# A change to a kernel

A Trainium2 kernel in raw Bass. Each change is traced through the code before it is run; then its result is given, and at the end why.

## The inputs

From the reference program:

~~~python
D_MODEL = 1024
BATCH = 1
SEQ = 1024
DEPTH = 1
DEC_BATCH = 1
DEC_SEQ = 32
PAST_LEN = 256
CHUNK = 64
MEM_LEN = 256
HG_HEADS = 4
HG_DIM = 128
HG_WIDTH = HG_HEADS * HG_DIM
FX_HEADS = 8
FX_DIM = 64
FX_WIDTH = FX_HEADS * FX_DIM
MIX_WIDTH = HG_WIDTH + FX_WIDTH
IN_COLS = 4 * HG_WIDTH + 3 * FX_WIDTH + FX_HEADS
Q_BLOCK = 128
XA_HEADS = 4
XA_DIM = D_MODEL // XA_HEADS
N_GROUPS = 4
EXPERTS_PER_GROUP = 8
N_EXPERTS = N_GROUPS * EXPERTS_PER_GROUP
TOP_K = 2
D_EXPERT = 512
ROW_BLOCK = 128
LN_EPS = 1e-5
RMS_EPS = 1e-6
DN_ALPHA = (2 * DEPTH) ** 0.25
DN_BETA = (8 * DEPTH) ** -0.25
kernel_name = 'hymba_style_hgrn2_fox_hmoe_stream_step'
F32 = jnp.float32
~~~

The reference program's inputs, by name, type and shape:

~~~text
x_prompt: float32 [1, 1024, 1024]
x_sample: float32 [1, 32, 1024]
cache_fox_k: float32 [1, 1, 256, 8, 64]
cache_fox_v: float32 [1, 1, 256, 8, 64]
cache_fox_logf: float32 [1, 1, 256, 8]
state_hgrn: float32 [1, 1, 4, 128, 128]
cache_mem_k: float32 [1, 1, 256, 4, 256]
cache_mem_v: float32 [1, 1, 256, 4, 256]
mem_prompt: float32 [1, 256, 1024]
w_in: float32 [1, 1024, 3592]
fox_fbias: float32 [1, 8]
hgrn_lb: float32 [2, 512]
hgrn_norm_g: float32 [1, 512]
w_out: float32 [1, 1024, 1024]
ln1_g: float32 [1, 1024]
ln1_b: float32 [1, 1024]
xa_wq: float32 [1, 1024, 1024]
xa_wk: float32 [1, 1024, 1024]
xa_wv: float32 [1, 1024, 1024]
xa_wo: float32 [1, 1024, 1024]
ln2_g: float32 [1, 1024]
ln2_b: float32 [1, 1024]
moe_w_group: float32 [1, 1024, 4]
moe_b_group: float32 [1, 4]
moe_w_expert: float32 [1, 1024, 32]
moe_b_expert: float32 [1, 32]
moe_w_gate: float32 [1, 32, 1024, 512]
moe_w_up: float32 [1, 32, 1024, 512]
moe_w_down: float32 [1, 32, 512, 1024]
ln3_g: float32 [1, 1024]
ln3_b: float32 [1, 1024]
~~~

## The kernel

This version passes the check below. Parts that the changes do not touch are left out, as marked.

~~~python
import numpy as np
import concourse.bass as bass
from concourse import mybir
from contextlib import ExitStack
F32 = mybir.dt.float32
I32 = mybir.dt.int32
U32 = mybir.dt.uint32
ALU = mybir.AluOpType
ACT = mybir.ActivationFunctionType
AX = mybir.AxisListType
P = 128
D = 1024
KD = D // P
SEQ, DEC = 1024, 32
T = SEQ + DEC
NT = (T + P - 1) // P
PAST, MEM = 256, 256
HH, HD = 4, 128
FH, FD = 8, 64
# ... lines 20 to 22 left out
DE = 512
KE = DE // P
# ... lines 25 to 27 left out
NB = NE + NOVER
ALPHA = 2.0 ** 0.25
LN_EPS, RMS_EPS = 1e-5, 1e-6
BANK = 512
# ... lines 32 to 35 left out
THIRD = T // 3
TQ = T // 4
C_HG, C_FX = HH * HD, FH * FD
def rows_of(t):
    return P if t < NT - 1 else DEC
def cols_of(t):
    return slice(t * P, t * P + rows_of(t))
def build(nc, io):
    ctx = ExitStack()
    with ctx:
        def sem(name):
            return ctx.enter_context(nc.semaphore(name))
# ... lines 48 to 56 left out
        ones = const(P)
        causal_add = const(P)
        keep_le = const(P)
        before = const(P)
# ... lines 61 to 68 left out
        lb = const(HH)
        lb1 = const(HH)
        gain = const(HH)
        nmax = const(4)
        rsum = const(4 * FH).rearrange("p (a h) -> p a h", h=FH)
        rinv = const(2 * FH).rearrange("p (a h) -> p a h", h=FH)
        ebend = const(HH * NT).rearrange("p (h c) -> p h c", c=NT)
# ... lines 76 to 91 left out
        eps_rms = const(1)
# ... lines 93 to 95 left out
        XT, W, MIX = 0, KD * T, KD * T + 8192
        R = MIX + KD * T
        def at(a, n):
            assert a + n <= ARENA, (a, n)
            return arena[:, a:a + n]
        def view(_at, names, **n):
            size = 1
            for v in n.values():
                size *= v
            return at(_at, size).rearrange(f"p ({names}) -> p {names}", **n)
        xT = view(XT, "k t", k=KD, t=T)
        wslot = [view(W + 4096 * s, "k n", k=KD, n=512) for s in range(2)]
        wrows = view(W, "k n", k=KD, n=D)
        mixT = view(MIX, "k t", k=KD, t=T)
        x_in = view(R, "t n", t=NT, n=D)
        qa = view(R, "h t", h=FH, t=T)
        fv = view(R + 8448, "t n", t=NT, n=C_FX)
# ... lines 113 to 118 left out
        fk = view(MIX, "t n", t=NT, n=C_FX)
# ... lines 120 to 122 left out
        small = MIX + 4608 + 3 * T
        lfc = at(small, PAST)
        dc = at(small + PAST, PAST)
# ... lines 126 to 140 stand in the diff
        mkT = view(R + 13312, "g j m", g=2, j=8, m=MEM)
        mvv = view(R + 17408, "g t n", g=2, t=2, n=D)
        x_res = view(R + 21504, "a n", a=2, n=D)
# ... lines 144 to 199 left out
        scrap = at(R + 9216, D)
        TAIL = [NT - 1] + list(range(NT - 1))
        psum = ctx.enter_context(nc.psum_tensor("psum", [P, 8 * BANK], F32))
# ... lines 203 to 209 stand in the diff
        cache_loaded = sem("cache_loaded")
        consts_ready = sem("consts_ready")
        pool_chain, dve_chain, act_chain = sem("pool_chain"), sem("dve_chain"), sem("act_chain")
# ... lines 213 to 220 left out
        f_ready, f_logged, b_ready = (sem(n) for n in ("f_ready", "f_logged", "b_ready"))
        k_ready = sem("k_ready")
        g_exped = sem("g_exped")
        arg_in_ready, arg_mid_ready, arg_end_ready = (sem(n) for n in ("arg_in_ready", "arg_mid_ready", "arg_end_ready"))
        arg_in_taken, exp_done = sem("arg_in_taken"), sem("exp_done")
        hA_dve, hA_pool = sem("hA_dve"), sem("hA_pool")
        state_in = [sem(f"state_in{i}") for i in range(2)]
        state_out = [sem(f"state_out{i}") for i in range(2)]
# ... lines 229 to 234 stand in the diff
        mem_rows_loaded, mem_loaded, mem_out = sem("mem_rows_loaded"), sem("mem_loaded"), sem("mem_out")
        xmax_ready, xexp_ready, xp_ready = sem("xmax_ready"), sem("xexp_ready"), sem("xp_ready")
# ... lines 237 to 251 left out
        fin_ready, mean_ready, centered = sem("fin_ready"), sem("mean_ready"), sem("centered")
        def banked(ps):
# ... lines 254 to 260 stand in the diff
                if b in bank_last:
                    _, _, c, n = jobs[bank_last[b]]
                    need[c] = max(need.get(c, 0), n + 1)
            for c, n in need.items():
                pe.wait_ge(evac[c], n)
            if consumer is not None:
                enter_job(key, banks, consumer)
            return psum[:, banks[0] * BANK:(banks[-1] + 1) * BANK]
        def enter_job(key, banks, consumer):
            assert key not in jobs
            jobs[key] = (len(jobs) + 1, banks, consumer, taken[consumer])
            taken[consumer] += 1
            for b in banks:
                bank_last[b] = key
        def filled(eng, key):
            n, banks, _, _ = jobs[key]
            eng.wait_ge(pe_done, n)
            return psum[:, banks[0] * BANK:(banks[-1] + 1) * BANK]
        def wait_count(eng, s, n):
            if not (isinstance(n, int) and n == 0):
                eng.wait_ge(s, n)
# ... lines 282 to 288 stand in the diff
            used[c] += 1
            ins.then_inc(evac[c], 1)
        def chain_of(eng, s):
            n = [0]
            def link(ins):
                n[0] += 1
                ins.then_inc(s, 1)
                eng.wait_ge(s, n[0])
# ... lines 297 to 299 left out
        off = {n: i * 512 for i, n in enumerate(("zq", "zf", "zi", "zg", "fq", "fk", "fv", "ff"))}
        def halves(w):
            v = w.rearrange("(k p) n -> p k n", p=P)
# ... lines 303 to 312 stand in the diff
            return W_ORDER.index(name) % 2
        def weights(eng, name):
            n = W_ORDER.index(name)
            eng.wait_ge(w_loaded[n % 2], 16 * (n // 2 + 1))
            return wslot[n % 2]
# ... lines 318 to 320 left out
        FOX_FIRST = [0, 5 * FH]
        FV_LATE = [1, NT - 1, 2, 3, 4, 5, 6, 7]
# ... lines 323 to 325 left out
        def key_blocks(i, h):
            if i < NT - 1:
                return [(ka[0:KX, h, j * P:(j + 1) * P], fv[:, j, h * FD:(h + 1) * FD], P) for j in range(i + 1)]
            return [(kac[0:KX, h, j * P:(j + 1) * P], fvc[:, j, h * FD:(h + 1) * FD], P) for j in range(2)] + \
                [(ka[0:KX, h, SEQ:T], fv[0:DEC, NT - 1, h * FD:(h + 1) * FD], DEC)]
# ... lines 331 to 336 stand in the diff
        def _(pe):
            mm = nc.tensor.matmul
# ... lines 339 to 341 left out
            def columns(key, banks, consumer, lhs, rhs):
                ps = free_banks(pe, key, banks, consumer)
                for k in range(KD):
                    for c in range(3):
                        last = mm(ps[:, c * BANK:c * BANK + THIRD], lhs(k), rhs[:, k, c * THIRD:(c + 1) * THIRD],
                                  start=(k == 0), stop=(k == KD - 1))
                last.then_inc(pe_done, 1)
            def rows(key, banks, consumer, lhs, rhs, n, width=512):
                ps = free_banks(pe, key, banks, consumer)
                q = width // 4
                for k in range(KD):
                    if n == DEC:
                        for j in range(4):
                            last = mm(ps[DEC * j:DEC * j + DEC, 0:q], lhs(k), rhs(k)[:, q * j:q * j + q],
                                      start=(k == 0), stop=(k == KD - 1))
                        continue
                    for c in range(width // 512):
                        last = mm(ps[0:n, c * 512:(c + 1) * 512], lhs(k), rhs(k)[:, c * 512:(c + 1) * 512],
                                  start=(k == 0), stop=(k == KD - 1))
                last.then_inc(pe_done, 1)
# ... lines 362 to 415 left out
            ring = [0]
            def values_quarter(t, quarter):
                key, n = ("FV", t), rows_of(t)
                bank = 3 if t != FV_LATE[-1] else 7
# ... lines 420 to 432 left out
            for p, (tiles, nbuf, banks, lag) in enumerate(FOX):
                steps = [(i, h) for i in tiles for h in range(FH)]
                for s in range(len(steps) + lag + 3):
# ... lines 436 to 465 left out
                    if 0 <= u < len(steps):
# ... lines 467 to 474 left out
                        bank = 6 + (FOX_FIRST[p] + u) // FH % 2
# ... lines 476 to 484 left out
                    if u >= 0 and u % FH == 0:
                        i, k = tiles[u // FH], FOX_FIRST[p] // FH + u // FH
                        pe.wait_ge(fo_ready, k + 1)
                        ps = free_banks(pe, ("OT", i), [4 + ring[0] % 2], "act")
                        ring[0] += 1
# ... lines 490 to 513 stand in the diff
                    o = c * P
# ... lines 515 to 535 stand in the diff
                    h, c = HG[s - 2]
# ... lines 537 to 543 stand in the diff
                        pe.wait_ge(state_in[h % 2], 16 * (h // 2 + 1))
                    elif c > 0:
                        emptied(pe, ("DS", s - 3))
# ... lines 547 to 555 stand in the diff
                    a = src[0:n, k:D:KD] if strided else src[0:n, k * P:(k + 1) * P]
                    last = turn(ps[:, k * P:k * P + n], a)
# ... lines 558 to 580 left out
            pe.wait_ge(hg_ready, HH)
# ... lines 582 to 616 left out
            ring = [0]
# ... lines 618 to 783 left out
        def _(sp):
            with nc.allow_non_contiguous_dma(reason="small parameters by column"):
                sp.dma_start(x_in[:, 0, :], io["x_prompt"][0, 0:P, :]).then_inc(x_loaded[0], 16)
                sp.dma_start(wslot[0], w_p[:, :, off["fk"]:off["fk"] + 512]).then_inc(w_loaded[0], 16)
# ... lines 788 to 804 left out
                sp.dma_start(wslot[1], w_p[:, :, off["fq"]:off["fq"] + 512]).then_inc(w_loaded[1], 16)
# ... lines 806 to 809 left out
            def load(name):
                n = W_ORDER.index(name)
                prev = W_LAST[W_ORDER[n - 2]]
                sp.wait_ge(pe_done, jobs[prev][0])
                if name[0:2] in ("wo", "xo"):
                    h = int(name[2])
                    src = halves(io["w_out"][0] if name[0:2] == "wo" else io["xa_wo"][0])[h]
                    dst = wrows[:, 4 * h:4 * h + 4, :]
                elif name[0] == "w":
                    src, dst = colhalf(io["xa_" + name[0:2]][0], int(name[2])), wslot[n % 2]
                else:
                    src, dst = w_p[:, :, off[name]:off[name] + 512], wslot[n % 2]
                sp.dma_start(dst, src).then_inc(w_loaded[n % 2], 16)
            load("fv")
            emptied(sp, ("FK", NT - 1))
            sp.dma_start(io["fox_k_p"].rearrange("(t p) n -> p t n", p=P), fk[:, 0:8, :]).then_inc(fk_out, 16)
            sp.dma_start(io["fox_k_s"], fk[0:DEC, 8, :]).then_inc(fk_out, 16)
            sp.wait_ge(ones_rows, 3)
            sp.wait_ge(decay_ready, 1)
            emptied(sp, ("XT", NT - 1, 1))
            emptied(sp, ("XT", NT - 1, 0))
# ... lines 831 to 867 stand in the diff
            for t in range(NT):
                if t >= 2:
                    emptied(sp, ("YO", t - 2))
# ... lines 871 to 873 left out
            sp.wait_ge(pe_done, jobs[("YO", NT - 1)][0])
# ... lines 875 to 896 left out
            sp.wait_ge(pe_done, jobs[("XS", NT - 1)][0])
            sp.dma_start(wd[1], down_w[1]).then_inc(wd_in[1], 16)
            x2_out(NT - 2)
            sp.wait_ge(pe_done, jobs[("XO", NT - 1)][0])
            sp.dma_start(gu[0][:, 0], gate_w[0]).then_inc(wg_in[0], 16)
            sp.wait_ge(pe_done, jobs[("YX", NT - 1)][0])
# ... lines 903 to 906 left out
            sp.wait_ge(pe_done, jobs[("RT", NT - 1)][0])
# ... lines 908 to 964 left out
        def _(act):
            A = nc.scalar.activation
            link = chain_of(act, act_chain)
            def copy_job(key, out, src):
                take(A(out, src, ACT.Copy), key)
# ... lines 970 to 985 left out
            A(lbr[:, :, :], lbr[:, :, :], ACT.Exp).then_inc(lb_exped, 1)
            act.wait_ge(ff_nabs, 1)
            A(ffe[0:FH, :], ffe[0:FH, :], ACT.Exp).then_inc(ff_exped, 1)
            act.wait_ge(ff_exped, 1)
            A(ffe[0:FH, :], ffe[0:FH, :], ACT.Ln, bias=1.0).then_inc(ff_logged, 1)
# ... lines 991 to 1001 left out
            for p, (tiles, nbuf, _, lag) in enumerate(FOX):
                steps = [(i, h) for i in tiles for h in range(FH)]
                for s in range(len(steps) + lag + 3):
                    if s < len(steps):
# ... lines 1006 to 1008 left out
                        if s >= nbuf:
                            key = ("PT", p, s - nbuf, 1)
                            act.wait_ge(pe_done, jobs[key if key in jobs else ("PT", p, s - nbuf, 0)][0])
# ... lines 1012 to 1022 left out
                    if u >= 0 and u % FH == 0:
                        i = tiles[u // FH]
                        ps = filled(act, ("OT", i)).rearrange("p (b t) -> p b t", t=P)
                        if p == 0 and u == 0:
# ... lines 1027 to 1073 stand in the diff
                if 0 <= s - 2 < len(HG):
# ... lines 1075 to 1090 stand in the diff
                A(rstd[0:n, u % 2:u % 2 + 1], lnv[0:n, u % 2:u % 2 + 1], ACT.Exp, scale=-0.5).then_inc(rstd_ready, 1)
            for i in range(2):
                act.wait_ge(state_out[i], 32 * HH // 2)
# ... lines 1094 to 1111 left out
            for s in range(NT + 3):
                if s < NT:
# ... lines 1114 to 1116 left out
                    if s >= 2:
                        act.wait_ge(pe_done, jobs[("XPT", s - 2)][0])
                    for h in range(XH):
                        last = A(xp[0:n, s % 2, h, :], ps[0:n, h * MEM:(h + 1) * MEM], ACT.Exp, scale=XD ** -0.5,
                                 bias=xmx[0:n, s % 2, h:h + 1], accum_out=xsm[0:n, s % 2, h:h + 1])
# ... lines 1122 to 1135 left out
            A(gl, gl, ACT.Exp).then_inc(route_exped, 1)
            A(vals[:, 4, :], vals[:, 4, :], ACT.Exp).then_inc(route_exped, 1)
# ... lines 1138 to 1215 left out
        def _(dve):
            V = nc.vector
            link = chain_of(dve, dve_chain)
            TS, TT, STT = V.tensor_scalar, V.tensor_tensor, V.scalar_tensor_tensor
            def copy_job(key, out, src):
                take(V.tensor_copy(out, src), key)
            def copy_rows(key, out, n):
                ps = filled(dve, key)
                if n == DEC:
                    for j in range(4):
                        last = V.tensor_copy(out[:, j * P:(j + 1) * P], ps[DEC * j:DEC * j + DEC, 0:P])
                    take(last, key)
                else:
                    copy_job(key, out, ps[0:n, :])
# ... lines 1230 to 1254 left out
            dve.wait_ge(evac["dve"], jobs[("LC",)][3] + 1)
# ... lines 1256 to 1263 left out
            TS(ffe[0:FH, :], ffz[0:FH, :], -1.0, None, ALU.mult).then_inc(decay_ready, 1)
# ... lines 1265 to 1269 left out
            for p, (tiles, nbuf, _, lag) in enumerate(FOX):
                steps = [(i, h) for i in tiles for h in range(FH)]
                for s in range(len(steps) + lag + 3):
# ... lines 1273 to 1295 left out
                    if 0 <= u < len(steps) and u % FH == 0:
# ... lines 1297 to 1302 left out
                        if k >= 2:
                            before_last = (FOX[0][0] + FOX[1][0])[k - 2]
                            dve.wait_ge(pe_done, jobs[("OT", before_last)][0])
                        take(TT(fo[0:nq, k % 2, :].rearrange("p (h d) -> p h d", d=FD), ps[0:nq, :, :],
# ... lines 1307 to 1333 stand in the diff
                TT(o[:, :, 64:P], b[:, :, 64:P], mid, ALU.subtract).then_inc(arg_mid_ready, 1)
            def clamp_arg(h):
                dve.wait_ge(arg_in_taken, h + 1)
                a = hA[h % 2][:, Q_IN, :]
# ... lines 1338 to 1343 stand in the diff
                    q = hq[:, h, 0:SEQ].rearrange("p (c l) -> p c l", l=P)[:, :, 64:P]
                    TT(o, o, q, ALU.mult)
                elif piece == 1:
# ... lines 1347 to 1372 stand in the diff
                    ps = filled(dve, ("SC", s))
                    if n == P:
# ... lines 1375 to 1378 left out
                if 0 <= s - 1 < len(HG):
# ... lines 1380 to 1382 left out
                    if c == 0:
                        if h >= 2:
                            dve.wait_ge(state_out[h % 2], 32 * (h // 2))
                        take(V.tensor_copy(S[:, 1, :], ps[:, 0:P]), ("DS", s - 1))
                    elif c < NT - 1:
                        dve.wait_ge(evac["dve"], jobs[("DS", s - 2)][3] + 1)
                        take(STT(S[:, c + 1, :], S[:, c, :], ebend[:, h, c:c + 1], ps[:, 0:P], ALU.mult, ALU.add), ("DS", s - 1))
# ... lines 1390 to 1408 stand in the diff
                ps = filled(dve, key)
                if n == DEC:
# ... lines 1411 to 1416 left out
                dve.wait_ge(evac["dve"], jobs[key][3] + 1)
                norm(u, t, ln_par[:, par, :], ln_par[:, par + 1, :])
            def norm(u, t, g, b):
# ... lines 1420 to 1425 left out
                STT(y, y, meanvar[0:n, u % 2, 0:1], g[0:n, :], ALU.subtract, ALU.mult).then_inc(normed, 1)
                dve.wait_ge(normed, u + 1)
                dve.wait_ge(rstd_ready, u + 1)
                STT(y, y, rstd[0:n, u % 2:u % 2 + 1], b[0:n, :], ALU.mult, ALU.add).then_inc(ln_ready, 1)
# ... lines 1430 to 1442 left out
            v, a, _, mask = big
# ... lines 1444 to 1625 left out
            def spilled(j, b, turn_n):
# ... lines 1627 to 1635 left out
                for a in range(NS):
                    n, s_a = 12 * j + 4 * NE + 4 * a, sg[:, a, :]
                    gate, up = (psum[:, (3 * b + a) * BANK + m * P:(3 * b + a) * BANK + m * P + P] for m in range(2))
# ... lines 1639 to 1658 left out
            for u in range(NT + 2):
                if u < NT:
# ... lines 1661 to 1670 left out
                    STT(y, y, ALPHA, pair, ALU.mult, ALU.add).then_inc(sum_ready, 1)
# ... lines 1672 to 1685 left out
        def _(pool):
            Q = nc.gpsimd
            link = chain_of(pool, pool_chain)
            Q.memset(zeros, 0.0).then_inc(zeros_ready, 1)
# ... lines 1690 to 1700 left out
            Q.memset(eps_rms, RMS_EPS).then_inc(consts_ready, 1)
# ... lines 1702 to 1707 left out
            Q.tensor_copy(keep_int, keep_le).then_inc(consts_ready, 1)
            pool.wait_ge(consts_ready, 2)
            Q.memset(ka[FD:KX, :, :], 1.0).then_inc(ones_rows, 1)
            Q.memset(kac[FD:KX, :, :], 1.0).then_inc(ones_rows, 1)
            pool.wait_ge(pe_done, jobs[("XT", NT - 1, 1)][0])
            Q.memset(qa[FD:KX, :, :], 1.0).then_inc(ones_rows, 1)
# ... lines 1714 to 1727 stand in the diff
                    .then_inc(arg_in_taken, 1)
                Q.tensor_tensor(H[:, K_END, 0:SEQ].rearrange("p (c l) -> p c l", l=P),
                                whole[:, :, P - 1:P].to_broadcast([P, 8, P]), whole, ALU.subtract)
                Q.tensor_tensor(H[:, K_END, SEQ:T], bs[:, DEC - 1:DEC].to_broadcast([P, DEC]), bs, ALU.subtract)\
                    .then_inc(arg_end_ready, 1)
# ... lines 1733 to 1747 stand in the diff
            Q.iota(e_iota, [[1, NE]], base=0, channel_multiplier=0, allow_small_or_imprecise_dtypes=True)
            Q.iota(e_rev, [[-1, NE]], base=NE, channel_multiplier=0, allow_small_or_imprecise_dtypes=True)
# ... lines 1750 to 1752 left out
            Q.memset(logits, 0.0).then_inc(consts_ready, 1)
# ... lines 1754 to 1814 left out
~~~

## The check

Each version is built for the chip and then run in the instruction-level simulator with its race detector on. The run must end, and the outputs must be finite and agree with the reference within bounds. A version can fail by a data race, a semaphore race, a deadlock, NaN or inf, wrong values, a read of memory that it has not written, or a refusal by the build. The simulator fills memory that was never written with NaN and refuses most reads of bytes that still belong to an earlier tile.

## Change 1, to the kernel above

~~~diff
--- before.py
+++ after.py
@@ -126,15 +126,15 @@
         lfc_in = view(small + 2 * PAST, "t n", t=2, n=FH)
         probs = [view(MIX, "a n", a=a, n=2 * D // a) for a in (4, 2)]
         probsT = [view(MIX + 2 * D, "a b t", a=a, b=16 // a, t=P) for a in (4, 2)]
-        hq = view(R, "h t", h=HH, t=T)
-        hk = view(R + 4224, "h t", h=HH, t=T)
-        hb = view(R + 8448, "h t", h=HH, t=T)
-        hv = view(R + 12672, "t n", t=NT, n=C_HG)
-        hA = [view(a, "i t", i=5, t=T) for a in (R + 17280, XT)]
-        tmp = at(R + 22560, T)
-        scT = view(R + 23616, "a t", a=3, t=P)
-        keT = view(R + 24000, "a t", a=3, t=P)
-        states = view(XT + 5 * T, "a c e", a=2, c=10, e=HD)
+        hq = mixT
+        hv = view(R, "t n", t=NT, n=C_HG)
+        hk = view(R + 4608, "a t", a=2, t=T)
+        hb = view(R + 6720, "a t", a=2, t=T)
+        hA = [view(a, "i t", i=5, t=T) for a in (R + 8832, R + 14112)]
+        tmp = at(R + 19392, T)
+        scT = view(R + 20448, "a t", a=3, t=P)
+        keT = view(R + 20832, "a t", a=3, t=P)
+        states = view(R + 23552, "a c e", a=2, c=10, e=HD)
         Q_IN, K_IN, Q_ALL, MIDDLE, K_END = range(5)
         x1 = view(R, "t n", t=NT, n=D)
         ln_par = view(R + 9216, "i n", i=4, n=D)
@@ -203,7 +203,7 @@
         x2_dram = nc.dram_tensor("x2_rows", [T, D], F32, kind="Internal").ap()
         y_dram = nc.dram_tensor("y_blocks", [NB * C, D], F32, kind="Internal").ap()
         pe_done = sem("pe_done")
-        evac = {"act": sem("act_evac"), "dve": sem("dve_evac")}
+        evac = {"act": sem("act_evac"), "dve": sem("dve_evac"), "gate": sem("gate_evac")}
         x_loaded = [sem(f"x_loaded{i}") for i in range(4)]
         w_loaded = [sem(f"w_loaded{i}") for i in range(2)]
         par_loaded = sem("par_loaded")
@@ -229,6 +229,7 @@
         fv_out = sem("fv_out")
         silu_step = sem("silu_step")
         sq_ready, rms_ready, hg_ready = sem("sq_ready"), sem("rms_ready"), sem("hg_ready")
+        ro_ready, gated = sem("ro_ready"), sem("gated")
         res_loaded = [sem(f"res_loaded{i}") for i in range(2)]
         lnp_loaded, ln3_loaded = sem("lnp_loaded"), sem("ln3_loaded")
         pre_ln, var_ready, rstd_ready, normed, ln_ready = (sem(n) for n in ("pre_ln", "var_ready", "rstd_ready", "normed", "ln_ready"))
@@ -254,7 +255,7 @@
             return ps.rearrange("p (b n) -> p b n", n=BANK)[:, :, 0:THIRD]
         def thirds(x):
             return x.rearrange("p (b n) -> p b n", n=THIRD)
-        jobs, bank_last, taken = {}, {}, {"act": 0, "dve": 0}
+        jobs, bank_last, taken = {}, {}, {"act": 0, "dve": 0, "gate": 0}
         def free_banks(pe, key, banks, consumer):
             need = {}
             for b in banks:
@@ -282,7 +283,7 @@
         def emptied(eng, key):
             _, _, c, n = jobs[key]
             eng.wait_ge(evac[c], n + 1)
-        used = {"act": 0, "dve": 0}
+        used = {"act": 0, "dve": 0, "gate": 0}
         def take(ins, key):
             _, _, c, n = jobs[key]
             assert used[c] == n, (key, used[c], n)
@@ -303,10 +304,10 @@
             return v[:, 0:4, :], v[:, 4:8, :]
         def colhalf(w, s):
             return w.rearrange("(p k) n -> p k n", k=KD)[:, :, s * 512:(s + 1) * 512]
-        W_ORDER = ["fk", "fq", "fv", "zf", "zq", "zg", "zi", "wo1", "wo0", "wk0", "wk1", "wv0", "wv1",
+        W_ORDER = ["fk", "fq", "fv", "zi", "zf", "zq", "zg", "wo1", "wo0", "wk0", "wk1", "wv0", "wv1",
                    "wq0", "wq1", "xo1", "xo0"]
-        W_LAST = {"fk": ("FK", NT - 1), "fq": ("FQ", 3), "fv": ("FV", NT - 2), "zf": ("ZF", 3), "zq": ("ZQ", 3),
-                  "zg": ("ZG", 3), "zi": ("ZI", NT - 1), "wo1": ("YO", NT - 2), "wo0": ("YO", NT - 1),
+        W_LAST = {"fk": ("FK", NT - 1), "fq": ("FQ", 3), "fv": ("FV", NT - 2), "zf": ("ZF", 3, 2), "zq": ("ZQ", 3, 2),
+                  "zg": ("ZG", 3, 2), "zi": ("ZI", NT - 1), "wo1": ("YO", NT - 2), "wo0": ("YO", NT - 1),
                   "wk0": ("MK", 1, 0), "wk1": ("MK", 1, 1), "wv0": ("MV", 1, 0), "wv1": ("MV", 1, 1),
                   "wq0": ("QP", 3), "wq1": ("QP", 7)}
         def slot_of(name):
@@ -331,6 +332,18 @@
         def score_cols(i):
             return (i + 1) * P if i < NT - 1 else PAST + DEC
         HG = [(h, c) for h in range(HH) for c in range(NT)]
+        HALVES = [(name, m, c, half) for name, m in
+                  [(n, m) for m in range(HH) for n in ("ZF", "ZQ")] + [("ZG", m) for m in range(HH)]
+                  for c in range(3) for half in range(2)]
+        PER_HEAD = 12
+        def hg_step(u):
+            steps = [s for s in range(len(HG) + 2) if PER_HEAD + 5 + 4 * s // 3 == u]
+            return steps[0] if steps else None
+        def hg_head(u, r):
+            h = (u - r) // PER_HEAD
+            return h if (u - r) % PER_HEAD == 0 and 0 <= h < HH else None
+        def third(c):
+            return slice(c * THIRD, (c + 1) * THIRD)
         PAIR = [psum[:, 2 * i * BANK:2 * i * BANK + D] for i in range(4)]
         block = ctx.enter_context(nc.Block())
         @block.tensor
@@ -490,24 +503,12 @@
                         for j in range(4):
                             last = turn(ps[:, j * P:j * P + rows_of(i)], fo[0:rows_of(i), k % 2, j * P:(j + 1) * P])
                         last.then_inc(pe_done, 1)
-            for name in ("zf", "zq", "zg"):
-                w = weights(pe, name)
-                for m in range(4):
-                    columns((name.upper(), m), [[0, 1, 2], [3, 4, 5]][m % 2], "act" if name == "zf" else "dve",
-                            lambda k: w[:, k, m * P:(m + 1) * P], xT)
-            w = weights(pe, "zi")
+            w_zi = weights(pe, "zi")
             for t in range(NT):
-                rows(("ZI", t), [6 + t % 2], "dve", lambda k: xT[:, k, cols_of(t)], lambda k: w[:, k, :], rows_of(t))
+                rows(("ZI", t), [t % 4], "dve", lambda k: xT[:, k, cols_of(t)], lambda k: w_zi[:, k, :], rows_of(t))
             def hg_state(h, c):
                 return states[:, h % 2, {0: None, NT - 1: 9}.get(c, c), :] if c else None
-            def hg_norm(h):
-                pe.wait_ge(sq_ready, h + 1)
-                ps = free_banks(pe, ("SS", h), [0, 1, 2], "act")
-                for c in range(3):
-                    last = mm(ps[:, c * BANK:c * BANK + THIRD], ones, tmp[:, c * THIRD:(c + 1) * THIRD],
-                              start=True, stop=True)
-                last.then_inc(pe_done, 1)
-            for s in range(len(HG) + 2):
+            def hg_pe(s):
                 if s < len(HG):
                     h, c = HG[s]
                     A, n = hA[h % 2], rows_of(c)
@@ -515,21 +516,22 @@
                     if c == 0:
                         pe.wait_ge(hA_dve, h + 1)
                         pe.wait_ge(hA_pool, h + 1)
-                    ps = free_banks(pe, ("SC", s), [s % 2], "dve")
+                    ps = free_banks(pe, ("SC", s), [4], "dve")
                     half = min(n, 64)
                     last = mm(ps[0:half, 0:half], A[:, K_IN, o:o + half], A[:, Q_IN, o:o + half], start=True, stop=True)
                     if n == P:
                         mm(ps[0:64, 64:P], A[:, MIDDLE, o:o + 64], A[:, MIDDLE, o + 64:o + P], start=True, stop=True)
                         last = mm(ps[64:P, 64:P], A[:, K_IN, o + 64:o + P], A[:, Q_IN, o + 64:o + P], start=True, stop=True)
                     last.then_inc(pe_done, 1)
-                    ps = free_banks(pe, ("KE", s), [2 + s % 2], "act")
+                    ps = free_banks(pe, ("KE", s), [5], "act")
                     turn(ps[0:n, 0:P], A[:, K_END, o:o + n]).then_inc(pe_done, 1)
                 if 0 <= s - 1 < len(HG):
                     h, c = HG[s - 1]
                     n = rows_of(c)
                     emptied(pe, ("KE", s - 1))
-                    emptied(pe, ("ZI", NT - 1))
-                    ps = free_banks(pe, ("DS", s - 1), [4 + s % 2], "dve")
+                    if s == 1:
+                        emptied(pe, ("ZI", NT - 1))
+                    ps = free_banks(pe, ("DS", s - 1), [6], "dve")
                     mm(ps[:, 0:P], keT[0:n, (s - 1) % 3, :], hv[0:n, c, h * HD:(h + 1) * HD], start=True, stop=True)\
                         .then_inc(pe_done, 1)
                 if 0 <= s - 2 < len(HG):
@@ -537,7 +539,7 @@
                     n = rows_of(c)
                     A = hA[h % 2]
                     emptied(pe, ("SC", s - 2))
-                    ps = free_banks(pe, ("HO", s - 2), [6 + s % 2], "act")
+                    ps = free_banks(pe, ("HO", s - 2), [7], "act")
                     last = mm(ps[:, 0:n], hv[0:n, c, h * HD:(h + 1) * HD], scT[0:n, (s - 2) % 3, 0:n],
                               start=True, stop=(c == 0))
                     if c == NT - 1:
@@ -547,9 +549,30 @@
                     if c:
                         last = mm(ps[:, 0:n], hg_state(h, c), A[:, Q_ALL, c * P:c * P + n], start=False, stop=True)
                     last.then_inc(pe_done, 1)
-                    if c == 1 and h > 0:
-                        hg_norm(h - 1)
-            hg_norm(HH - 1)
+            ring = [0]
+            def next_bank():
+                ring[0] += 1
+                return ring[0] % 4
+            for u, (name, m, c, half) in enumerate(HALVES):
+                if (name, m, c, half) in (("ZF", 0, 0, 0), ("ZQ", 0, 0, 0), ("ZG", 0, 0, 0)):
+                    w_z = {**(w_z if u else {}), name: weights(pe, name.lower())}
+                if half == 0:
+                    bank = next_bank()
+                    free_banks(pe, None, [bank], None)
+                for k in range(4 * half, 4 * half + 4):
+                    last = mm(psum[:, bank * BANK:bank * BANK + THIRD], w_z[name][:, k, m * P:(m + 1) * P],
+                              xT[:, k, third(c)], start=(k == 0), stop=(k == KD - 1))
+                if half == 1:
+                    enter_job((name, m, c), [bank], "gate" if name == "ZG" else "act")
+                    last.then_inc(pe_done, 1)
+                if hg_step(u) is not None:
+                    hg_pe(hg_step(u))
+                h = hg_head(u, 32)
+                if h is not None:
+                    pe.wait_ge(sq_ready, h + 1)
+                    for c3 in range(3):
+                        ps = free_banks(pe, ("SS", h, c3), [next_bank()], "act")
+                        mm(ps[:, 0:THIRD], ones, hA[h % 2][:, K_IN, third(c3)], start=True, stop=True).then_inc(pe_done, 1)
             def turn_rows(key, banks, consumer, src, n, strided=True):
                 ps = free_banks(pe, key, banks, consumer)
                 for k in range(KD):
@@ -831,37 +854,40 @@
             sp.dma_start(qa[FD:FD + 1, :, :], ffz[0:FH, :]).then_inc(decay_placed, 16)
             sp.dma_start(ka[FD + 1:FD + 2, :, :], ffe[0:FH, :]).then_inc(decay_placed, 16)
             sp.dma_start(kac[FD + 1:FD + 2, :, :], dc[0:FH, :]).then_inc(decay_placed, 16)
-            load("zf")
+            load("zi")
             emptied(sp, ("FV", NT - 2))
             sp.dma_start(io["fox_v_p"].rearrange("(t p) n -> p t n", p=P), fv[:, 0:8, :]).then_inc(fv_out, 16)
             sp.dma_start(io["fox_v_s"], fv[0:DEC, 8, :]).then_inc(fv_out, 16)
-            load("zq")
+            load("zf")
             emptied(sp, ("LF",))
             store(io["logf_p"].rearrange("(t p) n -> p t n", p=P), lf_out[:, 0:8, :])
             store(io["logf_s"], lf_out[0:DEC, 8, :])
-            load("zg")
-            load("zi")
+            load("zq")
             state_src = io["state_hgrn"][0, 0]
+            def state_load(h):
+                sp.dma_start(states[:, h % 2, 9, :], state_src[h]).then_inc(state_in[h % 2], 16)
             def states_out(h):
                 emptied(sp, ("DS", h * NT + NT - 1))
                 sp.dma_start(io["state_p"][h], states[:, h % 2, 8, :]).then_inc(state_out[h % 2], 16)
                 sp.dma_start(io["state_s"][h], states[:, h % 2, 0, :]).then_inc(state_out[h % 2], 16)
-            for h in range(HH):
-                if h < 2:
-                    sp.wait_ge(pe_done, jobs[("ZI", NT - 1)][0])
-                else:
-                    sp.wait_ge(pe_done, jobs[("HO", (h - 2) * NT + NT - 1)][0])
-                    emptied(sp, ("DS", (h - 2) * NT + NT - 1))
-                sp.dma_start(states[:, h % 2, 9, :], state_src[h]).then_inc(state_in[h % 2], 16)
-                if h >= 1:
-                    states_out(h - 1)
-                if h == 0:
-                    load("wo1")
-                    load("wo0")
-            states_out(HH - 1)
+            state_load(0)
+            state_load(1)
+            states_out(0)
+            sp.wait_ge(pe_done, jobs[("HO", NT - 1)][0])
+            state_load(2)
+            load("zg")
+            states_out(1)
+            sp.wait_ge(pe_done, jobs[("HO", 2 * NT - 1)][0])
+            state_load(3)
+            load("wo1")
+            states_out(2)
+            states_out(3)
+            load("wo0")
             sp.wait_ge(hg_ready, HH)
             for i, n in enumerate(("ln1_g", "ln1_b", "ln2_g", "ln2_b")):
                 sp.dma_start(ln_par[:, i, :], io[n].to_broadcast([P, D])).then_inc(lnp_loaded, 16)
+            for i in range(2):
+                sp.wait_ge(state_out[i], 32 * HH // 2)
             sp.dma_start(mem_in, io["mem_prompt"][0].rearrange("(t p) n -> p t n", p=P)).then_inc(mem_rows_loaded, 16)
             def rows_in(t):
                 return io["x_prompt"][0, t * P:(t + 1) * P, :] if t < NT - 1 else io["x_sample"][0]
@@ -1027,47 +1053,26 @@
                             act.wait_ge(decay_placed, 48)
                             emptied(act, ("LF",))
                         copy_job(("OT", i), mixT[:, 4:8, cols_of(i)], ps[:, :, 0:rows_of(i)])
-            for m in range(HH):
-                ps = filled(act, ("ZF", m))
-                take(A(thirds(hk[:, m, :]), banked(ps), ACT.Exp, scale=-1.0), ("ZF", m))
-            def log_f(h):
-                act.wait_ge(f_ready, h + 1)
-                A(hb[:, h, :], hk[:, h, :], ACT.Ln).then_inc(f_logged, 1)
-            def gate_exp(m):
-                ps = filled(act, ("ZG", m))
-                if m:
-                    act.wait_ge(evac["dve"], jobs[("ZG", m - 1)][3] + 1)
-                A(thirds(tmp), banked(ps), ACT.Exp, scale=-1.0).then_inc(g_exped, 1)
             def head_exp(h, piece):
-                H = hA[h % 2]
+                H, b = hA[h % 2], hb[:, h % 2, :]
                 if piece == 0:
                     act.wait_ge(arg_mid_ready, h + 1)
                     A(H[:, MIDDLE, 0:SEQ], H[:, MIDDLE, 0:SEQ], ACT.Exp).then_inc(exp_done, 1)
                 elif piece == 1:
-                    A(ebend[:, h, 0:NT - 1], hb[:, h, P - 1:SEQ:P], ACT.Exp)
-                    A(ebend[:, h, NT - 1:NT], hb[:, h, T - 1:T], ACT.Exp)
-                    A(H[:, Q_ALL, :], hb[:, h, :], ACT.Exp).then_inc(exp_done, 1)
+                    A(ebend[:, h, 0:NT - 1], b[:, P - 1:SEQ:P], ACT.Exp)
+                    A(ebend[:, h, NT - 1:NT], b[:, T - 1:T], ACT.Exp)
+                    A(H[:, Q_ALL, :], b, ACT.Exp).then_inc(exp_done, 1)
                 elif piece == 2:
                     act.wait_ge(arg_end_ready, h + 1)
                     A(H[:, K_END, :], H[:, K_END, :], ACT.Exp).then_inc(exp_done, 1)
                 elif piece == 3:
                     act.wait_ge(arg_in_ready, h + 1)
+                    if h >= 2:
+                        act.wait_ge(ro_ready, h - 1)
                     A(H[:, K_IN, :], H[:, Q_IN, :], ACT.Exp, scale=-1.0).then_inc(exp_done, 1)
                 else:
                     A(H[:, Q_IN, :], H[:, Q_IN, :], ACT.Exp).then_inc(exp_done, 1)
-            act.wait_ge(fv_out, 32)
-            for h in range(HH):
-                log_f(h)
-            for h in range(HH):
-                gate_exp(h)
-            for piece in range(5):
-                head_exp(0, piece)
-            def rms(h):
-                ps = filled(act, ("SS", h))
-                take(A(thirds(tmp), banked(ps), ACT.Ln, bias=eps_rms, scale=1.0 / HD), ("SS", h))
-                emptied(act, ("SS", h))
-                A(tmp, tmp, ACT.Exp, scale=-0.5).then_inc(rms_ready, 1)
-            for s in range(len(HG) + 2):
+            def hg_act(s):
                 if s < len(HG):
                     n = rows_of(HG[s][1])
                     copy_job(("KE", s), keT[0:n, s % 3, :], filled(act, ("KE", s))[0:n, 0:P])
@@ -1075,16 +1080,44 @@
                     h, c = HG[s - 2]
                     n = rows_of(c)
                     copy_job(("HO", s - 2), hq[:, h, c * P:c * P + n], filled(act, ("HO", s - 2))[:, 0:n])
-                    if c == 1 and h > 0:
-                        rms(h - 1)
                     if c == NT - 1:
                         act.wait_ge(evac["act"], jobs[("HO", s - 2)][3] + 1)
-                        if h > 0:
-                            act.wait_ge(hg_ready, h)
-                        A(tmp, hq[:, h, :], ACT.Square).then_inc(sq_ready, 1)
-                if s < len(HG) and HG[s][0] + 1 < HH and 3 <= HG[s][1] <= 7:
-                    head_exp(HG[s][0] + 1, HG[s][1] - 3)
-            rms(HH - 1)
+                        A(hA[h % 2][:, K_IN, :], hq[:, h, :], ACT.Square).then_inc(sq_ready, 1)
+            act.wait_ge(fv_out, 32)
+            for u, (name, m, c, half) in enumerate(HALVES):
+                if half == 1:
+                    ps = filled(act, (name, m, c))[:, 0:THIRD]
+                    if name == "ZF":
+                        if m >= 2 and c == 0:
+                            act.wait_ge(hA_pool, m - 1)
+                        take(A(hk[:, m % 2, third(c)], ps, ACT.Exp, scale=-1.0), (name, m, c))
+                    elif name == "ZQ":
+                        copy_job((name, m, c), hq[:, m, third(c)], ps)
+                    else:
+                        if m:
+                            act.wait_ge(gated, 3 * (m - 1) + c + 1)
+                        A(tmp[:, third(c)], ps, ACT.Exp, scale=-1.0).then_inc(g_exped, 1)
+                if hg_step(u) is not None:
+                    hg_act(hg_step(u))
+                h = hg_head(u, 7)
+                if h is not None:
+                    act.wait_ge(f_ready, h + 1)
+                    if h >= 2:
+                        act.wait_ge(arg_end_ready, h - 1)
+                    A(hb[:, h % 2, :], hk[:, h % 2, :], ACT.Ln).then_inc(f_logged, 1)
+                for r, pieces in ((10, (0, 1)), (11, (2,)), (12, (3,)), (13, (4,))):
+                    h = hg_head(u, r)
+                    if h is not None:
+                        for piece in pieces:
+                            head_exp(h, piece)
+                h = hg_head(u, 32)
+                if h is not None:
+                    root = hA[h % 2][:, K_IN, :]
+                    for c3 in range(3):
+                        ps = filled(act, ("SS", h, c3))[:, 0:THIRD]
+                        take(A(root[:, third(c3)], ps, ACT.Ln, bias=eps_rms, scale=1.0 / HD), ("SS", h, c3))
+                    emptied(act, ("SS", h, 2))
+                    A(root, root, ACT.Exp, scale=-0.5).then_inc(rms_ready, 1)
             def ln_scale(u, n):
                 act.wait_ge(var_ready, u + 1)
                 link(A(lnv[0:n, u % 2:u % 2 + 1], meanvar[0:n, u % 2, 1:2], ACT.Ln, bias=eps_ln[0:n, :]))
@@ -1307,27 +1340,32 @@
                                 rinv[0:nq, k % 2, :].unsqueeze(2).to_broadcast([nq, FH, FD]), ALU.mult), ("O", i))
                         emptied(dve, ("O", i))
                         V.tensor_copy(rinv[0:1, k % 2, 0:1], rinv[0:1, k % 2, 0:1]).then_inc(fo_ready, 1)
-            for m in range(HH):
-                k = hk[:, m, :]
-                emptied(dve, ("ZF", m))
-                link(TS(k, k, 1.0, None, ALU.add))
-                link(V.reciprocal(k, k))
-                TS(k, k, lb1[:, m:m + 1], lb[:, m:m + 1], ALU.mult, ALU.add).then_inc(f_ready, 1)
-            for m in range(HH):
-                copy_job(("ZQ", m), thirds(hq[:, m, :]), banked(filled(dve, ("ZQ", m))))
-                dve.wait_ge(f_logged, m + 1)
-                TS(hk[:, m, :], hk[:, m, :], -1.0, 1.0, ALU.mult, ALU.add).then_inc(k_ready, 1)
+            dve.wait_ge(fv_out, 32)
+            V.memset(scT, 0.0)
+            for t in range(NT):
+                n = rows_of(t)
+                copy_rows(("ZI", t), hv[0:n, t, :], n)
+            def forget_third(h, c):
+                f = hk[:, h % 2, third(c)]
+                emptied(dve, ("ZF", h, c))
+                link(TS(f, f, 1.0, None, ALU.add))
+                link(V.reciprocal(f, f))
+                last = TS(f, f, lb1[:, h:h + 1], lb[:, h:h + 1], ALU.mult, ALU.add)
+                if c == 2:
+                    last.then_inc(f_ready, 1)
+            def keys_and_sums(h):
+                k = hk[:, h % 2, :]
+                dve.wait_ge(f_logged, h + 1)
+                TS(k, k, -1.0, 1.0, ALU.mult, ALU.add).then_inc(k_ready, 1)
                 for c in range(NT):
-                    b = hb[:, m, cols_of(c)]
+                    b = hb[:, h % 2, cols_of(c)]
                     last = V.tensor_tensor_scan(b, one_col.to_broadcast([P, rows_of(c)]), b, 0.0, ALU.mult, ALU.add)
                 last.then_inc(b_ready, 1)
             def middle_arg(h):
                 dve.wait_ge(b_ready, h + 1)
-                if h == 1:
-                    dve.wait_ge(pe_done, jobs[("ZI", NT - 1)][0])
                 if h >= 2:
                     dve.wait_ge(pe_done, jobs[("HO", (h - 2) * NT + NT - 1)][0])
-                b = hb[:, h, 0:SEQ].rearrange("p (c l) -> p c l", l=P)
+                b = hb[:, h % 2, 0:SEQ].rearrange("p (c l) -> p c l", l=P)
                 o = hA[h % 2][:, MIDDLE, 0:SEQ].rearrange("p (c l) -> p c l", l=P)
                 mid = b[:, :, 63:64].to_broadcast([P, 8, 64])
                 TT(o[:, :, 0:64], mid, b[:, :, 0:64], ALU.subtract)
@@ -1338,6 +1376,7 @@
                 TS(a, a, CLAMP, -CLAMP, ALU.min, ALU.max).then_inc(arg_in_ready, 1)
             def query(h, piece):
                 H = hA[h % 2]
+                emptied(dve, ("ZQ", h, 2))
                 dve.wait_ge(exp_done, 5 * h + (1, 2, 5)[piece])
                 if piece == 0:
                     o = H[:, MIDDLE, 0:SEQ].rearrange("p (c l) -> p c l", l=P)[:, :, 64:P]
@@ -1347,26 +1386,22 @@
                     TT(H[:, Q_ALL, :], H[:, Q_ALL, :], hq[:, h, :], ALU.mult)
                 else:
                     TT(H[:, Q_IN, :], H[:, Q_IN, :], hq[:, h, :], ALU.mult).then_inc(hA_dve, 1)
-            middle_arg(0)
-            clamp_arg(0)
-            for m in range(HH):
-                dve.wait_ge(g_exped, m + 1)
-                ps = filled(dve, ("ZG", m))
-                link(TS(tmp, tmp, 1.0, None, ALU.add))
-                link(V.reciprocal(tmp, tmp))
-                take(STT(thirds(mixT[:, m, :]), banked(ps), gain[:, m:m + 1], thirds(tmp), ALU.mult, ALU.mult), ("ZG", m))
-            dve.wait_ge(fv_out, 32)
-            for t in range(NT):
-                n = rows_of(t)
-                copy_rows(("ZI", t), hv[0:n, t, :], n)
-                if t in (1, 2, 3):
-                    query(0, t - 1)
-            link(V.memset(scT, 0.0))
             def read_out(h):
                 dve.wait_ge(rms_ready, h + 1)
-                link(TT(hq[:, h, :], hq[:, h, :], tmp, ALU.mult))
-                TT(mixT[:, h, :], mixT[:, h, :], hq[:, h, :], ALU.mult).then_inc(hg_ready, 1)
-            for s in range(len(HG) + 2):
+                TT(hq[:, h, :], hq[:, h, :], hA[h % 2][:, K_IN, :], ALU.mult).then_inc(ro_ready, 1)
+                dve.wait_ge(ro_ready, h + 1)
+            def gate_third(m, c):
+                g = tmp[:, third(c)]
+                dve.wait_ge(g_exped, 3 * m + c + 1)
+                link(TS(g, g, 1.0, None, ALU.add))
+                link(V.reciprocal(g, g))
+                ps = filled(dve, ("ZG", m, c))[:, 0:THIRD]
+                take(STT(g, ps, gain[:, m:m + 1], g, ALU.mult, ALU.mult), ("ZG", m, c))
+                emptied(dve, ("ZG", m, c))
+            def gate_head(m, c):
+                last = TT(mixT[:, m, third(c)], mixT[:, m, third(c)], tmp[:, third(c)], ALU.mult)
+                last.then_inc(gated, 1)
+            def hg_dve(s):
                 if s < len(HG):
                     h, c = HG[s]
                     n = rows_of(c)
@@ -1390,19 +1425,30 @@
                     else:
                         dve.wait_ge(state_in[h % 2], 16 * (h // 2 + 1))
                         take(STT(S[:, 0, :], S[:, 9, :], ebend[:, h, c:c + 1], ps[:, 0:P], ALU.mult, ALU.add), ("DS", s - 1))
-                if 0 <= s - 2 < len(HG):
-                    h, c = HG[s - 2]
-                    if c == 1 and h > 0:
-                        read_out(h - 1)
-                if s < len(HG) and HG[s][0] + 1 < HH:
-                    h, c = HG[s]
-                    if c == 2:
-                        middle_arg(h + 1)
-                    elif c == 4:
-                        clamp_arg(h + 1)
-                    elif c in (5, 6, 8):
-                        query(h + 1, (5, 6, 8).index(c))
+            for u in range(len(HALVES) + 1):
+                if hg_step(u) is not None:
+                    hg_dve(hg_step(u))
+                for c in range(3):
+                    h = hg_head(u, 2 * c + 2)
+                    if h is not None:
+                        forget_third(h, c)
+                for r, work in ((8, keys_and_sums), (9, middle_arg), (11, clamp_arg), (34, read_out)):
+                    h = hg_head(u, r)
+                    if h is not None and (work is not read_out or h < HH - 1):
+                        work(h)
+                for piece in range(3):
+                    h = hg_head(u, 12 + piece)
+                    if h is not None:
+                        query(h, piece)
+                if u >= 2 and HALVES[u - 1][0] == "ZG" and HALVES[u - 1][3] == 1:
+                    _, m, c, _ = HALVES[u - 1]
+                    gate_third(m, c)
+                    if m < HH - 1:
+                        gate_head(m, c)
+                        if c == 2:
+                            V.tensor_copy(rinv[0:1, 0, 0:1], rinv[0:1, 0, 0:1]).then_inc(hg_ready, 1)
             read_out(HH - 1)
+            TT(mixT[:, HH - 1, :], mixT[:, HH - 1, :], tmp, ALU.mult).then_inc(hg_ready, 1)
             def add_and_norm(u, t, key, res, par):
                 n = rows_of(t)
                 y = x1[0:n, t, :]
@@ -1714,14 +1760,12 @@
             def keys_args(h):
                 H, n = hA[h % 2], NT
                 pool.wait_ge(b_ready, h + 1)
-                if h == 1:
-                    pool.wait_ge(pe_done, jobs[("ZI", NT - 1)][0])
                 if h >= 2:
                     pool.wait_ge(pe_done, jobs[("HO", (h - 2) * NT + NT - 1)][0])
-                b = hb[:, h, 0:SEQ]
+                b = hb[:, h % 2, 0:SEQ]
                 half = b.rearrange("p (c l) -> p c l", l=64)
                 whole = b.rearrange("p (c l) -> p c l", l=P)
-                bs = hb[:, h, SEQ:T]
+                bs = hb[:, h % 2, SEQ:T]
                 Q.tensor_tensor(H[:, Q_IN, 0:SEQ].rearrange("p (c l) -> p c l", l=64), half,
                                 half[:, :, 31:32].to_broadcast([P, 16, 64]), ALU.subtract)
                 Q.tensor_tensor(H[:, Q_IN, SEQ:T], bs, bs[:, 15:16].to_broadcast([P, DEC]), ALU.subtract)\
@@ -1733,15 +1777,15 @@
             def keys(h):
                 H = hA[h % 2]
                 o = H[:, MIDDLE, 0:SEQ].rearrange("p (c l) -> p c l", l=P)[:, :, 0:64]
-                k = hk[:, h, 0:SEQ].rearrange("p (c l) -> p c l", l=P)[:, :, 0:64]
+                k = hk[:, h % 2, 0:SEQ].rearrange("p (c l) -> p c l", l=P)[:, :, 0:64]
                 pool.wait_ge(exp_done, 5 * h + 1)
                 Q.tensor_tensor(o, o, k, ALU.mult)
                 pool.wait_ge(exp_done, 5 * h + 3)
-                Q.tensor_tensor(H[:, K_END, :], H[:, K_END, :], hk[:, h, :], ALU.mult)
+                Q.tensor_tensor(H[:, K_END, :], H[:, K_END, :], hk[:, h % 2, :], ALU.mult)
                 pool.wait_ge(exp_done, 5 * h + 4)
-                Q.tensor_tensor(H[:, K_IN, :], H[:, K_IN, :], hk[:, h, :], ALU.mult).then_inc(hA_pool, 1)
-            pool.wait_ge(k_ready, HH)
+                Q.tensor_tensor(H[:, K_IN, :], H[:, K_IN, :], hk[:, h % 2, :], ALU.mult).then_inc(hA_pool, 1)
             for h in range(HH):
+                pool.wait_ge(k_ready, h + 1)
                 keys_args(h)
                 keys(h)
             pool.wait_ge(pe_done, jobs[("MT", 1)][0])
~~~

### Trace

1. The hunks, in order.
 - Views: `hq = mixT`; `hv`, `hk`, `hb`, both `hA`, `tmp`, `scT`, `keT` and `states` move inside R; `hk` and `hb` become two-deep.
 - Semaphores and counters: `evac["gate"]`, `ro_ready`, `gated`, and "gate" entries in `taken` and `used`.
 - Weights: `W_ORDER` becomes zi, zf, zq, zg; `W_LAST` gets three-part keys.
 - Schedule helpers: `HALVES`, `hg_step`, `hg_head`, `third`.
 - PE: ZI in banks 0-3; SC, KE, DS, HO in banks 4, 5, 6, 7; Z thirds and SS thirds share a ring over 0-3.
 - SP: new load order, state loads and stores; a `state_out` wait before `mem_in`.
 - ACT, DVE: work indexed by u; gates computed by thirds in `tmp`.
 - Pool: `k_ready` per head, parity indices, ZI waits removed.

2. Schedule numbers. `HALVES` has 48 + 24 = 72 entries. ZF m is at u=12m..12m+5, ZQ m at 12m+6..12m+11, ZG m from 48+6m. `hg_step` gives u = 17 + 4s//3: s=0 at 17, s=18 at 41, s=37 at 66. The last HO of head h is issued at s=9h+10, so u=12h+30. SS is at 12h+32 and, for heads 0 to 2, `read_out` at 12h+34. All 38 steps have distinct u below 72, so none is lost.

3. Space. hv 0-4608, hk -6720, hb -8832, hA -14112 and -19392, tmp -20448, scT -20832, keT -21216, states 23552-26112, offsets from R. Nothing overlaps. R is 25088, so the end is word 51200; `at` asserts against `ARENA`, whose value is left out.

4. Do the new places still hold Fox data? ZI is queued after all Fox matmuls and transposes, and the Trainium skill's TensorE page says matmuls complete in program order, so `filled` on ZI or ZF covers PE reads of the old operands. The `fv` store is covered by `wait_ge(fv_out, 32)` on ACT and DVE, and Pool follows `b_ready`. `memset(scT)` comes before ZI, but DVE has already consumed the last O, behind every score matmul. The remaining Fox view addresses are left out.

5. Does `hq = mixT` meet the `fk` store? fk is MIX 0-4608 and heads 0-3 are 0-4224. The passing ACT copy into `mixT[:, 4:8]` starts at 4224, already inside fk, earlier on the same queue. The line waiting on `fk_out` is left out; the printed lines show no new failure here.

6. Weight slots. load("zi") n=3 waits FQ 3; zf n=4 waits FV NT-2; zq n=5 waits ZI NT-1; zg n=6 waits ("ZF",3,2), u=41; wo1 waits ("ZQ",3,2), u=47. PE waits are zi 32 on slot 1, zf 48 on slot 0, zq 48 on slot 1, zg 64 on slot 0. Each equals the number of loads in that slot times 16. SP reaches load("zg") after HO(8), at u=30, well before PE asks at u=48.

7. States. `state_load(0)` follows load("zq"), which waited for the last ZI. `state_load(2)` overwrites slot 9 of set 0 after `emptied` DS(8) and HO(8); `state_load(3)` after DS(17) and HO(17). DVE head 2 at c=0 waits `state_out[0]` at 32, issued from `states_out(0)`; head 3 needs `states_out(1)`, queued only behind u=41 and earlier events, while that DVE step is at u=54. No cycle. The final totals are 64 on each, as SP waits.

8. Ring banks. SS falls at even u (32, 44, 56, 68), where half 0 has just left an open sum in bank b. Could SS clear it? Three `next_bank()` calls give b+1, b+2, b+3 modulo 4, never b, and `bank` is not reassigned before half 1. The PSUM page limits a start flag's clearing to its own bank, so the sum survives. At u=56 bank b+3 last held ("ZG",1,0), evacuated by DVE at its u=56; that needs only ACT at 55. At u=68 the same holds for ("ZG",3,0). No deadlock.

9. Take order. At odd u PE enters the Z job, then KE, then HO; ACT takes the Z job, then `hg_act`, then SS. DVE takes nine ZI, then SC(s) and DS(s-1), as entered. ZG counts separately on "gate", in order. The asserts hold.

10. hk and hb reuse. ZF m=2 at u=25 waits `hA_pool` 1, Pool's last use of `hk[:,0]`; DVE's use preceded `k_ready`. Ln for head 2 waits `arg_end_ready` 1, so Pool's args are done; ACT has already waited `arg_mid_ready` 1 for the DVE read, and its own reads for `ebend` and Q_ALL are covered by its wait for `f_ready` 3, which DVE raises after it has waited `exp_done` 2. Heads 1 and 3 repeat this with 2.

11. hA reuse. MIDDLE, Q_IN and K_END of head h wait HO of head h-2; Q_ALL follows through `arg_mid_ready`. K_IN lives longer, holding squares and root. For h=2 the writer at ACT u=36 waits `ro_ready` 1, raised by DVE at u=34. The SS reads finished before ACT's Ln. Ln on third c3 rewrites only the third whose SS matmul is complete; the whole-row Exp waits for SS third 2. Closed.

12. hq within a head. `query` waits for ("ZQ",h,2), after which all three thirds exist. HO copies overwrite hq only after SC waited `hA_dve` h+1, raised by the last query read. Square waits the last HO evacuation.

13. The gate. DVE handles ("ZG",m,c) at u=50+6m+2c: head 0 from 50, head 1 from 56, head 2 from 62; their `read_out` calls are at 34, 46, 58 and end with a self-wait on `ro_ready`. ACT rewrites a tmp third after `gated` 3(m-1)+c+1; head 3 third 2 needs 9, and 9 increments exist. The PSUM read by STT follows `g_exped`, so ACT and DVE do not meet in the bank. Head 3 leaves `gated` alone and is multiplied whole after `read_out(3)`; every third had its `emptied` wait. The loop to u=72 catches ("ZG",3,2).

14. `hg_ready`: three copies plus the last TT make 4, matching PE and SP. The copy does not itself depend on the gate product, but it follows it on a strict FIFO queue, and the fourth increment follows many self-waited instructions. `ln_par` overlaps `hA[0]` only after all its uses.

15. Dropped `link` on memset(scT): ZI copies and chained forget ops stand between it and the first SC. Pool operands are SBUF only, so none breaks the rule that GpSimd cannot access PSUM.

16. The forecast weighs two unprinted facts, `ARENA` and the `fk_out` waiter, against a schedule whose printed waits all close. The riskiest new access is K_IN as square and root storage, closed by `act.wait_ge(ro_ready, h - 1)`. The version should run correctly.

Verdict before the run: it passes the check (chance of passing: 84 in 100).

### Result

The version deadlocked.

~~~text
DeadlockException: Deadlock detected!
simulate(): machine quiescent with 46 timeline(s) still parked — deadlock:
  core 0 I-10042: parked on SemWait { wait: SyncWait { sync_type: semaphore, id: 100, ant_name: Some("pe_done"), wait_mode: sem_ge_imm, wait_value: Some(479), wait_reg: None }, receive_overhead_ns: 35 }
  core 0 I-2625: parked on SemWait { wait: SyncWait { sync_type: semaphore, id: 103, ant_name: Some("gate_evac"), wait_mode: sem_ge_imm, wait_value: Some(5), wait_reg: None }, receive_overhead_ns: 29 }
[cut]
~~~

## Trying a fix

The message, cut after two of 46 timelines, parks one on `gate_evac` 5 and one on `pe_done` 479. Count 5 is ("ZG",1,1). Half 0 of u=56 is ring call 35, bank 3; the three SS calls take 0, 1, 2, so u=58 gets bank 3 again. PE waits there before `hg_pe(31)`. DVE empties ("ZG",1,1) at its own u=58, but after `hg_dve(31)`, which waits for SC(31) from that `hg_pe(31)`. The change's placement of the gate block last in the DVE loop sets it off. DVE must free the bank before waiting for the step. Moving the block first keeps banks and job order. At u=70 ("ZG",3,1) is reused likewise, but no step stands there.

~~~diff
--- before.py
+++ after.py
@@ -1427,4 +1427,11 @@
                         take(STT(S[:, 0, :], S[:, 9, :], ebend[:, h, c:c + 1], ps[:, 0:P], ALU.mult, ALU.add), ("DS", s - 1))
             for u in range(len(HALVES) + 1):
+                if u >= 2 and HALVES[u - 1][0] == "ZG" and HALVES[u - 1][3] == 1:
+                    _, m, c, _ = HALVES[u - 1]
+                    gate_third(m, c)
+                    if m < HH - 1:
+                        gate_head(m, c)
+                        if c == 2:
+                            V.tensor_copy(rinv[0:1, 0, 0:1], rinv[0:1, 0, 0:1]).then_inc(hg_ready, 1)
                 if hg_step(u) is not None:
                     hg_dve(hg_step(u))
@@ -1441,11 +1448,4 @@
                     if h is not None:
                         query(h, piece)
-                if u >= 2 and HALVES[u - 1][0] == "ZG" and HALVES[u - 1][3] == 1:
-                    _, m, c, _ = HALVES[u - 1]
-                    gate_third(m, c)
-                    if m < HH - 1:
-                        gate_head(m, c)
-                        if c == 2:
-                            V.tensor_copy(rinv[0:1, 0, 0:1], rinv[0:1, 0, 0:1]).then_inc(hg_ready, 1)
             read_out(HH - 1)
             TT(mixT[:, HH - 1, :], mixT[:, HH - 1, :], tmp, ALU.mult).then_inc(hg_ready, 1)
~~~

At u=58 `gate_third(1, 1)` now needs only PE and ACT work of u=57, so it raises `gate_evac` to 5 and PE reaches `hg_pe(31)`. The gate count is separate, so the take asserts hold. Each `read_out(m)` still precedes its gates: u=34, 46, 58 against 50, 56, 62. No space or semaphore total changes. The remaining risk is a race or wrong values after the point where the run stopped, in code left out or never reached. Chance of passing: 86 in 100.

The patched version passed the check.

The pass confirms that the cycle is gone and shows no second fault in simulation; the patched version was not run on a chip. The patch cures the fault; where both stand at one u, the Hgrn step now waits behind the gate. The bank draw for ("SS", h, c3) was another place to mend. "needs only PE and ACT work of u=57" omits `gated` 2, from DVE's u=52. "Each `read_out(m)` still precedes its gates" fails for head 3: `gate_third(3, c)` comes before `read_out(3)`. Which job 479 belongs to depends on left-out job counts.

## Why change 1 failed

The rule comes from the code: each engine runs its waits in order, so a count raised behind a wait for work that the first waiter has yet to issue closes a cycle. Before the change every ZG job was taken before the first Hgrn step. A chip would hang too; the Trainium skill's page on debugging hangs lists unsatisfiable semaphore waits as a cause.

The trace in hindsight. Step 8 went wrong. It found the three banks to be "b+1, b+2, b+3 modulo 4, never b", tested the sum blocks themselves, and ended "No deadlock". It never took the next call, which gives b+4, the same bank. Step 16 repeats the error when it speaks of a schedule whose printed waits all close.

The rest was already on the page. Step 13 placed the DVE work of ("ZG", m, c) at u=50+6m+2c, and step 2's formula gives the step that shares that u. The DVE loop printed `hg_dve(hg_step(u))` before `gate_third(m, c)`, while PE calls `free_banks` before `hg_pe`.

The same bank return is harmless after u=32 and u=44, where ACT evacuates first at its odd u.

Step 14 leans on a FIFO queue for completion of the gate product. Nothing in the message bears on that, and the patched version passed with that line as it was.

To carry over. When extra allocations are drawn from a modulo bank ring, compute the bank of the next ordinary allocation after each extra block, then check whether its consumer's evacuation sits behind work that the producer issues only after that wait.
